# A change to a kernel

A Trainium2 kernel in raw Bass. Each change is traced through the code before it is run; then its result is given, and at the end why.

## The inputs

From the reference program:

~~~python
D_MODEL = 1024
BATCH = 1
SEQ = 512
DEPTH = 1
DEC_BATCH = 1
DEC_SEQ = 1024
PAST_LEN = 128
D_RNN = 1280
N_LRU_BLOCKS = 8
LRU_BLOCK = D_RNN // N_LRU_BLOCKS
LRU_C = 8.0
LRU_CONV_W = 4
LRU_CONV_PAD = (2, 1)
HEAD_DIM = 128
N_HEADS = D_MODEL // HEAD_DIM
N_KV_HEADS = 2
GROUP = N_HEADS // N_KV_HEADS
WINDOW = 128
BLOCK = 128
N_BUCKETS = 32
MAX_DISTANCE = 128
Q_DIM = N_HEADS * HEAD_DIM
KV_DIM = N_KV_HEADS * HEAD_DIM
D_FF = 3 * D_MODEL
FFN_CONV_W = 3
FFN_CONV_PAD = (1, 1)
ALPHA = (2.0 * DEPTH) ** 0.25
BETA = (8.0 * DEPTH) ** -0.25
LN_EPS = 1e-5
NEG_INF = -1e30
SPLIT_SIZES = (D_RNN, D_RNN, Q_DIM, KV_DIM, KV_DIM, D_MODEL, D_MODEL)
SPLIT_IDX = tuple(sum(SPLIT_SIZES[:i + 1]) for i in range(len(SPLIT_SIZES) - 1))
D_IN = sum(SPLIT_SIZES)
V_OFF = 2 * D_RNN + Q_DIM + KV_DIM
kernel_name = "hybrid_rglru_swa_encoder"
~~~

The reference program's inputs, by name, type and shape:

~~~text
x_prompt: float32 [1, 512, 1024]
x_sample: float32 [1, 1024, 1024]
rel_table: float32 [32, 8]
w_in: float32 [1, 1024, 6144]
b_in: float32 [1, 6144]
w_lru_conv: float32 [1, 4, 1280]
b_lru_conv: float32 [1, 1280]
w_rg_a: float32 [1, 2, 8, 160, 160]
b_rg_a: float32 [1, 2, 8, 160]
w_rg_x: float32 [1, 2, 8, 160, 160]
b_rg_x: float32 [1, 2, 8, 160]
lru_lambda: float32 [1, 2, 1280]
w_lru_out: float32 [1, 1280, 1024]
attn_sink: float32 [1, 8]
w_attn_out: float32 [1, 1024, 1024]
w_o: float32 [1, 1024, 1024]
b_o: float32 [1, 1024]
ln1_g: float32 [1, 1024]
ln1_b: float32 [1, 1024]
w_up: float32 [1, 1024, 6144]
b_up: float32 [1, 6144]
w_ffn_conv: float32 [1, 3, 6144]
b_ffn_conv: float32 [1, 6144]
w_down: float32 [1, 3072, 1024]
b_down: float32 [1, 1024]
ln2_g: float32 [1, 1024]
ln2_b: float32 [1, 1024]
~~~

## The kernel

This version passes the check below. Parts that the changes do not touch are left out, as marked.

~~~python
import math
from contextlib import ExitStack, contextmanager
import numpy as np
import concourse.bass as bass
from concourse import mybir
F32 = mybir.dt.float32
F32R = mybir.dt.float32r
ALU = mybir.AluOpType
ACT = mybir.ActivationFunctionType
P = 128
D_MODEL = 1024
KD = D_MODEL // P
D_RNN = 1280
BLOCKS = 8
BLOCK_CH = D_RNN // BLOCKS
REST = BLOCK_CH - P
HALF = P // REST
RT = BLOCKS + BLOCKS // HALF
# ... lines 19 to 25 left out
CH = 512
# ... lines 27 to 34 left out
SEQS = (1024, 512)
NAMES = ("x_sample", "x_prompt")
TMAX = max(SEQS)
# ... lines 38 to 54 left out
QKV_GROUP = ((0, 1, 2, 3, 1, 0), (0, 1, 0, 1, 0, 1))
# ... lines 56 to 69 left out
def first_slab(q, phase):
    return q * SLABS_SEQ + FIRST[phase]
# ... lines 72 to 93 left out
def build(nc, A, out):
    ctx = ExitStack()
    with ctx:
# ... lines 97 to 105 left out
        def part(start):
# ... lines 107 to 136 left out
        X = [wide, narrow]
# ... lines 138 to 144 left out
        tau = [[place(f"tau{n}{i}", [P, TMAX]) for i in range(2)] for n in range(2)]
# ... lines 146 to 178 left out
        YR = [[place(f"YR{n}", [P, RT - BLOCKS, TMAX], F32R) for n in "HL"], narrow_yr]
# ... lines 180 to 194 left out
        HL = place("HL", [P, FG, TMAX], F32R)
# ... lines 196 to 221 left out
        part(at_w)
        x_tok = [place(f"x_tok{i}", [P, SLAB])[:, 0:D_MODEL] for i in range(4)]
        part(at_gs)
        x1 = [place(f"x1{i}", [P, CH]) for i in range(2)]
        ps = ctx.enter_context(nc.psum_tensor("ps", [P, 8, CH], F32))
        def scratch(name, shape, dtype=F32):
            return nc.dram_tensor(name, shape, dtype).ap()
        w_split = scratch("w_split", (SLABS_SEQ, P, 2, SLAB))
        gs_dram = scratch("gs_dram", (BLOCKS, 96, GATEW))
# ... lines 231 to 238 stand in the diff
        def sem(name):
            return ctx.enter_context(nc.semaphore(name))
        class PerSeq:
            every = []
            def __init__(self, name):
                self.sem = sem(name)
                PerSeq.every.append(self.sem)
            def __getitem__(self, q):
                return self.sem
        def of_each(name):
            return [sem(f"{name}_{q}") for q in range(len(SEQS))]
# ... lines 250 to 258 left out
        slab_done = sem("slab_done")
# ... lines 260 to 277 left out
        gate_evac = of_each("gate_evac")
# ... lines 279 to 281 left out
        rest_moved = of_each("rest_moved")
# ... lines 283 to 287 left out
        scan_done = of_each("scan_done")
        y_ready = of_each("y_ready")
        y_stored = of_each("y_stored")
# ... lines 291 to 304 left out
        pt_split = PerSeq("pt_split")
        attn_full = PerSeq("attn_full")
# ... lines 307 to 312 stand in the diff
        gate_loaded = [PerSeq(f"gate_loaded{i}") for i in range(2)]
        z_stored = [PerSeq(f"z_stored{i}") for i in range(2)]
# ... lines 315 to 345 left out
        class Order:
            def __init__(self, eng, s):
                self.eng, self.sem, self.count, self.turns = eng, s, 0, 0
            def __call__(self, ins):
                self.count += 1
                ins.then_inc(self.sem, 1)
                self.eng.wait_ge(self.sem, self.turns + self.count)
# ... lines 353 to 361 left out
        def end_phase(eng, number, wait=True):
            eng.drain().then_inc(phase_end, 1)
            if wait:
                eng.wait_ge(phase_end, 3 * number)
# ... lines 366 to 376 left out
        REST_TILE = HALF
# ... lines 378 to 386 left out
        slab_at = {e: i for i, e in enumerate(order_lru)}
# ... lines 388 to 393 left out
        def group_free(eng, q, p):
            if p >= (2 + AHEAD if q else 2):
                last = proj_order[p - 2]
                if last[0] == "u":
                    eng.wait_ge(raw_read[q], channel_at[last[1:]] + 1)
                else:
                    eng.wait_ge(proj_evac[q], gelu_at[last] + 1)
        def feature_tile(h, jj):
            return BLOCKS + h if jj == REST_TILE else HALF * h + jj
        def behind_gates(h, jj):
            at = slab_at[("gates", h, jj)] + 1
            out = []
            while at < len(order_lru) and order_lru[at][0] != "gates":
# ... lines 407 to 409 left out
        phases = ["lru", "attn", "mlp"]
        def out_row(q, tt):
            last = SEQS[q] // P - 1
            if tt in (0, last):
                return raw[0][:, 0:D_MODEL]
            return raw[1][:, 0:D_MODEL] if tt == last - 1 else acc[:, tt - 1, :]
        def out_sem(q, tt):
# ... lines 417 to 422 stand in the diff
            return 4 if is_short(T) else 2
        def gate_bank(i, T):
            return 4 + i % 4 if is_short(T) else 4 + 2 * (i % 2)
        def stack_rests(eng, q, T, h, jj):
            eng.wait_ge(u_split[q], channel_at[(h, REST_TILE)] + 1)
            rows = slice(REST * jj, REST * (jj + 1))
            for n, src in enumerate((ur_head, ur_tail, ur_head)):
                eng.dma_start(u_stack[REST * n:REST * (n + 1), 0:T].bitcast(F32), src[rows, 0:T].bitcast(F32)).then_inc(stack_moved[q], 16)
        def move_rest_gates(eng, q, T, h, jj):
            eng.wait_ge(gate_evac[q], 5 * (HALF * h + jj + 1) + gate_banks(T))
            for m in range(4):
                eng.dma_start(sigr[m][REST * jj:REST * (jj + 1), 0:T],
                              sig_rest[REST * m:REST * (m + 1), 0:T]).then_inc(rest_moved[q], 16)
        def square(d, T):
            if is_short(T):
                return sq[:, d * T:(d + 1) * T]
            return (sq, sig_rest)[d][:, 0:T]
# ... lines 440 to 447 stand in the diff
                def load(s, slot, src, width=D_MODEL):
                    sp.wait_ge(split_done, s + 1)
                    sp.dma_start(raw[slot][:, 0:width], src).then_inc(raw_in[slot], 16)
                def save(s, slot, width=D_MODEL):
                    sp.wait_ge(split_done, s + 3)
                    sp.dma_start(w_split[s, :, :, 0:width], slabs[0][slot][:, :, 0:width].bitcast(F32)).then_inc(
                        w_saved[slot] if slot < 5 else wo_saved, 16)
# ... lines 455 to 479 stand in the diff
                        save(n - 2, n % 2, width_of[n - 2])
# ... lines 481 to 486 stand in the diff
                        stack_rests(sp, 0, T, 1, 0)
                blk = BLOCKS - 1
                def two_at_a_time(phase, array, width, width_ahead, between=lambda: None):
                    s0 = first_slab(0, phase)
                    for k in range(2):
                        load(s0 + k, k, array[k, :, :], width)
                        save(s0 + k - 2, k, width_ahead)
                        if phase == "attn" and order_lru[s0 + k - 2][0] == "gates":
                            sp.dma_start(gs_dram[blk, :, :], gs[:, :].bitcast(F32)).then_inc(gs_saved, 16)
                    between()
                    with sp.Fori(0, SLABS[phase] // 2 - 1) as i:
                        for k in range(2):
# ... lines 499 to 513 stand in the diff
                s0 = first_slab(0, "w_o")
                for n in range(KD):
                    load(s0 + n, n % 2, A["w_out"][n, :, :])
                    save(s0 + n - 2, slot_of(0, "w_o", n - 2) if n >= 2 else n)
                s0 = first_slab(0, "mlp")
# ... lines 519 to 521 left out
                with sp.Fori(0, NG - 1) as i:
# ... lines 523 to 527 left out
                for slot in range(5):
                    sp.wait_ge(w_saved[slot], 16 * TOTAL[0][slot])
                sp.wait_ge(wo_saved, 16 * 6)
                sp.wait_ge(gs_saved, 16 * BLOCKS)
                T = SEQS[1]
                mlp_end = first_slab(0, "mlp") + 12 * (NG - 1) + 3
                last_gates = None
                for n, (kind, h, jj) in enumerate(order_lru):
                    s = first_slab(1, "lru") + n
                    if n < 4:
                        if n == 3:
                            sp.wait_ge(x_split, 2 * KD)
# ... lines 540 to 542 left out
                    fetch(free, n, slot_of(1, "lru", n), width_of[n])
                    if kind == "gates":
                        blk = HALF * h + jj
                        if blk:
# ... lines 547 to 552 stand in the diff
                            store_y(sp, 1, T, h, jj - 2)
                    if (kind, h, jj) == ("g", 1, 0):
                        stack_rests(sp, 1, T, 1, 0)
                for phase, width in (("attn", D_MODEL), ("y_lru", SLAB), ("y_attn", D_MODEL)):
                    for n in range(SLABS[phase]):
                        free = first_slab(1, phase) + n - 4 + 3
# ... lines 559 to 561 left out
                        if (phase, n) in WITH:
                            k = WITH.index((phase, n))
                            sp.wait_ge(phase_end, 3 * end_of(1, "attn"))
                            fetch(free, FIRST["w_o"] + k, slot_of(1, "w_o", k))
                fetch(first_slab(1, "mlp") - SLABS["w_o"] - 4 + 3, FIRST["w_o"] + 6, slot_of(1, "w_o", 6))
                fetch(first_slab(1, "w_o") + 2, FIRST["w_o"] + 7, slot_of(1, "w_o", 7))
                s0 = first_slab(1, "mlp")
                for n in range(12):
                    if n == 1:
                        sp.wait_ge(res_taken[1], T // P - 2)
                    if n == 2:
                        sp.wait_ge(res_taken[1], T // P)
# ... lines 574 to 580 left out
            def _(pool):
                order = Order(pool, pool_step)
                pool.sem_inc(split_done, 2)
                def split(s, slot, landed, width, saves):
                    pool.wait_ge(raw_in[slot], landed)
                    pool.wait_ge(slab_done, s + 1)
# ... lines 587 to 601 left out
                if True:
                    q, T = 0, SEQS[0]
                    s0 = first_slab(q, "lru")
                    gate = 0
# ... lines 606 to 622 left out
                    for k in range(KD):
                        pool.wait_ge(raw_in[k % 2], landed(s0, k // 2, 0))
                        if k < 2:
                            pool.wait_ge(slab_done, first_slab(q, "y_lru") + SLABS["y_lru"] + 2)
                        elif k < 6:
                            pool.wait_ge(slab_done, s0 + 2)
# ... lines 629 to 632 left out
                        pool.tensor_tensor(tail, raw[k % 2][:, 0:D_MODEL], head.bitcast(F32), ALU.subtract).then_inc(split_done, 1)
                        pool.wait_ge(split_done, s0 + k + 3)
                    s0 = first_slab(q, "mlp")
                    def split_mlp(s, n, landed, free, saves):
                        slot = SLOT[n]
                        pool.wait_ge(raw_in[n % 2], landed)
                        pool.wait_ge(slab_done, free)
# ... lines 640 to 643 left out
                        pool.tensor_tensor(half(0, slot, 1)[:, 0:D_MODEL], raw[n % 2][:, 0:D_MODEL],
                                           half(0, slot, 0)[:, 0:D_MODEL].bitcast(F32), ALU.subtract).then_inc(split_done, 1)
# ... lines 646 to 661 left out
                for k in range(KD):
                    x_q, head, tail = (z[:, k, 0:T] for z in (x_in[q], *X[q]))
                    pool.wait_ge(x_head_done, KD * q + k + 1)
                    pool.tensor_tensor(tail, x_q, head.bitcast(F32), ALU.subtract).then_inc(x_split, 1)
# ... lines 666 to 671 left out
            def _(pe):
                pe.sem_inc(slab_done, 2)
# ... lines 674 to 685 left out
                def slab_in(q, phase, n, g=0):
                    if q == 0:
                        pe.wait_ge(split_done, first_slab(q, phase) + 12 * g + n + 3)
# ... lines 689 to 694 left out
                def project(group, T, phase, n, nk=KD, rhs=x_rhs, ready=None, g=0):
                    slab_in(q, phase, n, g)
                    product(group, T, nk, slab_lhs(slot_of(q, phase, n)), rhs, ready).then_inc(slab_done, 1)
                for q, T in enumerate(SEQS):
# ... lines 699 to 703 left out
                    def gates(h, jj):
# ... lines 705 to 707 left out
                        if q:
                            pe.wait_ge(stack_in, 16 * (BLOCKS + blk + 1))
# ... lines 710 to 713 left out
                        for m in range(5):
                            first = gate_bank(5 * blk + m, T)
                            pe.wait_ge(gate_evac[q], 5 * blk + m + 1)
# ... lines 717 to 725 left out
                            last.then_inc(gate_full[q] if m < 4 else slab_done, 1)
# ... lines 727 to 736 left out
                    for m in range(EARLY):
                        if m < 2:
                            group_free(pe, q, 20 + m)
                        else:
                            pe.wait_ge(gate_evac[q], 41 if m == 2 else 40 + gate_banks(T) - 1 if is_short(T) else 42)
                        project(m, T, "attn", m)
                    end_phase(pe, end_of(q, "lru"), wait=False)
# ... lines 744 to 749 left out
                    for kv in range(KV):
# ... lines 751 to 791 left out
                        def mixture_gates(n, side):
# ... lines 793 to 806 left out
                            if per_block == 2 or side == 1:
                                last.then_inc(slab_done, 1)
# ... lines 809 to 849 left out
                    s0 = first_slab(q, "y_lru")
                    def y_rhs(t, kk, c):
                        if kk < BLOCKS:
# ... lines 853 to 860 stand in the diff
                        slab_in(q, "y_lru", m)
                        y_product(m, range(BLOCKS))
                    for m in range(2):
                        y_product(m, range(BLOCKS, RT)).then_inc(slab_done, 1)
                    for m in range(2, KD):
                        pe.wait_ge(prod_taken[q], m + 1)
                        slab_in(q, "y_lru", m)
                        y_product(m, range(RT)).then_inc(slab_done, 1)
                    pe.wait_ge(at_in[q], 32 * (KD // 2))
                    for m in range(KD):
                        pe.wait_ge(prod_taken[q], KD + m + 1)
                        project(m % 2, T, "y_attn", m, KD, lambda t, kk, c: AT[q][t][:, kk, c * CH:(c + 1) * CH])
                    s0 = first_slab(q, "w_o")
                    nt = T // P
                    TH = T // 2
# ... lines 876 to 902 left out
                    for tt in range(nt // 2, nt):
# ... lines 904 to 908 left out
                        for k in range(KD):
                            last = mixed_out(tt, k)
                            if tt == nt - 1:
                                last.then_inc(slab_done, 1)
# ... lines 913 to 925 left out
                    def up_half(n, side):
                        at = side * TH
                        dst = ps[:, 2 * n + at // CH, at % CH:at % CH + TH]
# ... lines 929 to 941 left out
                    def down_part(g, tt, kk):
                        pair = (tt + 2) % 4
                        pe.wait_ge(h_split[q], FG * g + kk + 1)
# ... lines 945 to 951 left out
                    def down(g, first):
                        for kk in range(FG):
                            for tt in range(first):
# ... lines 955 to 960 left out
                                if tt == nt - 1:
                                    last.then_inc(slab_done, 1)
                                elif kk == FG - 1:
                                    last.then_inc(down_full[q], 1)
                        for tt in range(first, nt):
# ... lines 966 to 969 left out
                            for kk in range(FG):
                                last = down_part(g, tt, kk)
                                if tt == nt - 1:
                                    last.then_inc(slab_done, 1)
# ... lines 974 to 979 left out
                    up_half(0, 1).then_inc(slab_done, 1)
                    up_half(1, 1).then_inc(slab_done, 1)
# ... lines 982 to 1001 left out
            def _(act):
                order = Order(act, act_step)
                A1 = nc.scalar.activation
# ... lines 1005 to 1009 left out
                def load_x(q, first=0, end=KD // 2):
                    for i in range(first, end):
                        act.dma_start(x_in[q][:, 2 * i:2 * i + 2, 0:SEQS[q]],
                                      A[f"xT{q}"][2 * i:2 * i + 2, :, :].rearrange("k p t -> p k t")).then_inc(x_landed[i], 16)
                def head_of_x(q, k):
                    act.wait_ge(x_landed[k // 2], 16 * (q + 1))
                    A1(X[q][0][:, k, 0:SEQS[q]], x_in[q][:, k, 0:SEQS[q]], ACT.Copy).then_inc(x_head_done, 1)
                load_x(0, 0, 2)
                act.dma_start(cols[:, :], A["cols"]).then_inc(cols_in, 16)
                load_x(0, 2)
                act.dma_start(onehot[:, :], A["onehot"]).then_inc(consts_in, 16)
# ... lines 1021 to 1027 stand in the diff
                            head_of_x(0, k)
                        act.wait_ge(cols_in, 16)
                        act.wait_ge(consts_ready, 2)
                        A1(lam_t[1], lam_t[0], ACT.Exp, scale=-1.0).then_inc(exp_lam, 1)
                    def make_constants():
                        act.wait_ge(rel_mm, 1)
                        A1(rel_row[:, :], ps[0:HEADS, 7, :], ACT.Copy).then_inc(rel_evac, 1)
# ... lines 1035 to 1038 left out
                    s0 = first_slab(q, "lru")
                    def take_projection(e, dst, func, b):
                        n = proj_at[e]
                        act.wait_ge(slab_done, s0 + slab_at[e] + 3)
                        A1(dst, psum(group_of(q, n), T), func, bias=b).then_inc(proj_evac[q], 1)
                    def take_channels(h, jj):
                        e, k = ("u", h, jj), HALF * h + jj
                        tile = feature_tile(h, jj)
                        act.wait_ge(slab_done, s0 + slab_at[e] + 3)
                        if jj < REST_TILE and k >= 2:
                            act.wait_ge(input_gated[q], 5 * ((k - 2) // HALF) + (k - 2) % HALF + 1)
                        A1((ur[h] if jj == REST_TILE else u[jj % 2])[:, 0:T], psum(group_of(q, proj_at[e]), T), ACT.Identity,
                           scale=col("conv_w", 2 * RT + tile), bias=conv_c[:, tile:tile + 1]).then_inc(conv_begun[q], 1)
                    def take_gelu(h, jj):
                        last = 5 * (h - 1) + HALF if jj == REST_TILE else side_user(h, jj, T)
                        if last is not None and last >= 0:
                            act.wait_ge(y_ready[q], last + 2)
                        take_projection(("g", h, jj), gelu_gr[:, 0:T] if jj == REST_TILE else side(gelu_g, jj, T),
                                        ACT.Gelu_apprx_tanh, col("b_g", feature_tile(h, jj)))
                    def take(kind, h, jj):
                        take_channels(h, jj) if kind == "u" else take_gelu(h, jj)
# ... lines 1060 to 1066 stand in the diff
                            A1(r[d], r[d], ACT.Exp, scale=decay_p[:, bass.ds(d * RT + tile, 1)]).then_inc(decay_done[q], 1)
                        for d in range(2):
                            act.wait_ge(decay_done[q], 6 * n + d + 3)
                            if d and jj < REST_TILE and not is_short(T):
                                act.wait_ge(rest_moved[q], 64 * (HALF * h + jj + 2))
                            A1(square(d, T), r[d], ACT.Square).then_inc(decay_done[q], 1)
                    def roots(h, jj):
                        n = 5 * h + jj
                        for d in range(2):
                            act.wait_ge(q_ready[q], 2 * n + d + 1)
                            A1(tau[n % 2][d][:, 0:T], tau[n % 2][d][:, 0:T], ACT.Sqrt).then_inc(root_done[q], 1)
                    if q:
                        act.wait_ge(out_stored[1], 16 * out_count(0)[1])
                    take("u", 0, REST_TILE)
# ... lines 1081 to 1088 left out
                    for h in range(2):
                        for jj in range(HALF):
                            blk = HALF * h + jj
                            last = side_user(h, jj, T)
                            for m in range(4):
                                act.wait_ge(gate_full[q], 4 * blk + m + 1)
                                if last is not None:
                                    act.wait_ge(scan_done[q], 2 * last + 4)
                                A1(side(sig[m], jj, T), gate_psum(5 * blk + m, T), ACT.Sigmoid,
                                   bias=col("b_gate", 8 * m + blk)).then_inc(gate_evac[q], 1)
                            act.wait_ge(slab_done, s0 + slab_at[("gates", h, jj)] + 3)
                            act.wait_ge(rest_moved[q], 64 * (blk + 1))
                            if h and jj == 0:
                                roots(0, REST_TILE)
                            A1(sig_rest[:, 0:T], gate_psum(5 * blk + 4, T), ACT.Sigmoid,
                               bias=col("b_gate_rest", blk)).then_inc(gate_evac[q], 1)
# ... lines 1105 to 1108 left out
                            act.wait_ge(gate_evac[q], 5 * blk + 2 + gate_banks(T))
# ... lines 1110 to 1123 left out
                        act.wait_ge(rest_moved[q], 64 * (HALF * h + HALF + 1))
# ... lines 1125 to 1130 left out
                    def evict(kv, n):
                        g = 6 * kv + n
                        act.wait_ge(slab_done, first_slab(q, "attn") + KV_AT[kv] + n + 3)
# ... lines 1134 to 1138 left out
                        src = psum(QKV_GROUP[kv][n], T)
# ... lines 1140 to 1148 left out
                    act.wait_ge(raw_read[q], RT)
                    act.wait_ge(input_gated[q], RT - 1)
                    for n in range(2):
                        evict(0, n)
                    store_y(act, q, T, 1, REST_TILE)
                    end_phase(act, end_of(q, "lru"))
                    act.sem_inc(up_evac[q], 2)
                    s0 = first_slab(q, "attn")
                    nb = T // P
                    per_block = 2 // len(chunks(T))
                    def mix_gate(m, slab, src):
                        act.wait_ge(slab_done, slab + 3)
                        if m >= 2:
                            act.wait_ge(mix_stored[m % 2][q], 16 * (m // 2))
                        A1(mix_out[m % 2][:, 0:T], src, ACT.Identity, bias=col("b_mix", m)).then_inc(mix_taken[q], 1)
                    def load_gate(i):
                        act.dma_start(gate_in[q][i % 2][:, 0:T], gate_dram[q][i, :, :]).then_inc(gate_loaded[i % 2][q], 16)
# ... lines 1166 to 1171 stand in the diff
                        act.wait_ge(rel_stored, 16)
                        act.dma_start(bias[:, :, :], bass.AP(rel_dram.tensor, kv * GROUP * P * RELW + P - 1,
                                                             [[RELW - 1, P], [P * RELW, GROUP], [1, BAND]])).then_inc(bias_in[q], 16)
# ... lines 1175 to 1182 left out
                        def exps(n):
# ... lines 1184 to 1191 left out
                            A1(stat[:, 12:16], stat[:, 16:20], ACT.Exp).then_inc(exp_done[q], 1)
                        def fills(n):
                            return [MIX_AT[kv] + f for f in range(n * per_block, min(FILLS[kv], (n + 1) * per_block))]
                        def heads_of(n):
# ... lines 1196 to 1200 left out
                            for i in range(hi - lo):
                                act.wait_ge(probs_turned[q], before + i + 1)
                                A1(PTH[:, i, :], ps[:, 4 + i, :], ACT.Copy).then_inc(pt_head[q], 1)
# ... lines 1204 to 1210 left out
                            A1(AOH[blk % 3][:, :], ps[:, 7, :], ACT.Copy).then_inc(ao_head[q], 1)
                        def store(n):
                            blk = kv * nb + n
                            act.wait_ge(ao_split[q], blk + 1)
                            for dst, src in ((ah_dram[q], AOH), (al_dram[q], AOL)):
                                act.dma_start(dst[GROUP * kv:GROUP * (kv + 1), :, n * P:(n + 1) * P].rearrange("h p t -> p h t"),
                                              src[blk % 3][:, :].bitcast(F32).rearrange("p (h t) -> p h t", h=GROUP)).then_inc(ao_stored[blk % 3][q], 16)
                        exps(0)
                        for n in range(nb):
# ... lines 1220 to 1222 left out
                            for m in fills(n):
                                store_mix_gate(m)
# ... lines 1225 to 1241 stand in the diff
                                          src[q][2 * i:2 * i + 2, :, :].rearrange("k p t -> p k t")).then_inc(at_in[q], 16)
                    def sigmoid(i):
                        act.wait_ge(gate_loaded[i % 2][q], 16 * (i // 2 + 1))
                        A1(gate_in[q][i % 2][:, 0:T], gate_in[q][i % 2][:, 0:T], ACT.Sigmoid).then_inc(gate_ready[q], 1)
# ... lines 1246 to 1265 left out
                    TH = T // 2
                    def load_x_tok(tt):
                        act.dma_start(x_tok[tt % 4], A[f"x{q}"][tt * P:(tt + 1) * P, :]).then_inc(x_tok_in[tt % 4][q], 16)
                    for tt in range(4):
                        if tt % 2 == 0:
                            act.wait_ge(slab_done, s0 + 1 + tt // 2)
# ... lines 1272 to 1288 left out
                    for tt in range(nt):
# ... lines 1290 to 1294 left out
                        A1(ln_stat(tt % 4)[:, 2:3], ln_stat(tt % 4)[:, 1:2], ACT.Sqrt).then_inc(std_ready[q], 1)
# ... lines 1296 to 1298 left out
                    for dst, name in ((g1_row, "ln1_g"), (b1_row, "ln1_b"), (down_row, "b_down")):
                        act.dma_start(dst[:, :], A[name].partition_broadcast(P)).then_inc(rows_in[q], 16)
# ... lines 1301 to 1303 left out
                    with act.Fori(0, NG) as g:
                        for n in range(FG):
                            for k, dst in enumerate((v_raw, g_raw)):
                                act.wait_ge(slab_done, s0 + 12 * g + 2 * n + k + 3)
# ... lines 1308 to 1311 left out
                            A1(g_conv[:, 0:T], g_conv[:, 0:T], ACT.Gelu_apprx_tanh).then_inc(gelu_done[q], 1)
# ... lines 1313 to 1323 left out
                    for tt in range(nt):
# ... lines 1325 to 1327 left out
                        A1(stat[:, 2:3], stat[:, 4:5], ACT.Sqrt, scale=1.0 / D_MODEL, bias=eps).then_inc(std2[q], 1)
# ... lines 1329 to 1339 left out
            def _(dve):
# ... lines 1341 to 1344 left out
                def tell(ins, s, value):
                    ins.then_inc(s, 1)
                    dve.wait_ge(s, value)
# ... lines 1348 to 1383 left out
                for q, T in enumerate(SEQS):
# ... lines 1385 to 1392 left out
                    def convolve(h, jj):
                        number, tile = channel_at[(h, jj)], feature_tile(h, jj)
                        dst = ur[h] if jj == REST_TILE else u[jj % 2]
                        src = psum(group_of(q, proj_at[("u", h, jj)]), T)
                        dve.wait_ge(conv_begun[q], number + 1)
                        order(V.tensor_tensor(dst[:, 0:2], dst[:, 0:2], edge_l[:, 2 * tile:2 * tile + 2], ALU.subtract))
                        order(V.tensor_tensor(dst[:, T - 1:T], dst[:, T - 1:T], edge_r[:, tile:tile + 1], ALU.subtract))
                        for k, to, at in ((1, slice(1, T), slice(0, T - 1)), (0, slice(2, T), slice(0, T - 2)),
                                          (3, slice(0, T - 1), slice(1, T))):
                            ins = V.scalar_tensor_tensor(out=dst[:, to], in0=src[:, at], scalar=col("conv_w", RT * k + tile),
# ... lines 1403 to 1407 left out
                    def split_channels(h, jj):
                        src, head, tail = (ur[h], ur_head, ur_tail) if jj == REST_TILE else (u[jj % 2], u_head, u_tail)
# ... lines 1410 to 1412 left out
                    def decay_steps(h, jj, r, i, chan):
# ... lines 1414 to 1416 left out
                        for d in range(2):
                            dve.wait_ge(decay_done[q], 6 * n + 5 + d)
                            tau_d = tau[n % 2][d][:, 0:T]
                            tell(V.scalar_tensor_tensor(out=tau_d, in0=square(d, T), scalar=1.0, in1=tau_d, op0=ALU.add, op1=ALU.mult),
                                 q_ready[q], 2 * n + d + 1)
                    def recur(h, jj, r, i, gate, between=lambda: None):
                        n = 5 * h + jj
                        tau_j = [t[:, 0:T] for t in tau[n % 2]]
                        for d in range(2):
                            dve.wait_ge(root_done[q], 2 * n + d + 1)
                            order(V.tensor_tensor(i[d], i[d], tau_j[d], ALU.mult))
                            o, a, b = (z if d == 0 else z[:, ::-1] for z in (tau_j[d], r[d], i[d]))
                            tell(V.tensor_tensor_scan(o, a, b, 0.0, ALU.mult, ALU.add), scan_done[q], 2 * n + d + 3)
# ... lines 1430 to 1440 stand in the diff
                    if q == 0:
                        convolution_constants()
                        log_sigmoid_of_lambda()
                    convolve(0, REST_TILE)
                    split_channels(0, REST_TILE)
# ... lines 1446 to 1448 left out
                    for h in range(2):
                        for jj in range(HALF):
                            blk = HALF * h + jj
                            if blk < BLOCKS - 1 and blk != HALF:
                                dve.wait_ge(slab_done, s0 + slab_at[("gates", h, jj)] + 3)
                                split_channels((blk + 1) // HALF, (blk + 1) % HALF)
                            dve.wait_ge(gate_evac[q], 5 * blk + 5 + gate_banks(T) - 1)
# ... lines 1456 to 1461 left out
                            if jj < HALF - 1 and blk + 2 < BLOCKS:
                                convolve((blk + 2) // HALF, (blk + 2) % HALF)
                        dve.wait_ge(rest_moved[q], 64 * (HALF * h + HALF + 1))
                        r_i = [z[:, 0:T] for z in sigr]
                        decay_steps(h, REST_TILE, r_i[0:2], r_i[2:4], ur[h])
                        if h == 0:
                            convolve(1, 1)
                        recur(h, REST_TILE, r_i[0:2], r_i[2:4], gelu_gr[:, 0:T], split_next if h == 0 else (lambda: None))
                    end_phase(dve, end_of(q, "lru"))
                    if q:
                        dve.wait_ge(cleared, 1)
                        dve.drain()
# ... lines 1474 to 1479 stand in the diff
                            vps = ps[:, TURN_BANK[kv]:TURN_BANK[kv] + T // CH, :].rearrange("p a b -> p (a b)")
                            vh, vl = (z[:, 0:nb, :].rearrange("p a b -> p (a b)") for z in (VH, VL))
                            order(V.tensor_copy(vh, vps))
# ... lines 1483 to 1489 stand in the diff
                            if kv:
                                dve.wait_ge(scores_full[q], GROUP * nb)
                            dve.wait_ge(qkv_evac[q], g + 1)
                            order(V.tensor_copy(hd, qkv[g % 2][:, 0:T]))
                            tell(V.tensor_tensor(tl, qkv[g % 2][:, 0:T], hd.bitcast(F32), ALU.subtract),
# ... lines 1495 to 1531 left out
                        def tails_of(n):
# ... lines 1533 to 1535 left out
                            for i in range(hi - lo):
                                dve.wait_ge(pt_head[q], before + i + 1)
                                tell(V.tensor_tensor(PTL[:, i, :], ps[:, 4 + i, :], PTH[:, i, :].bitcast(F32), ALU.subtract),
# ... lines 1539 to 1542 left out
                            tell(V.tensor_tensor(AOL[blk % 3][:, :], ps[:, 7, :], AOH[blk % 3][:, :].bitcast(F32), ALU.subtract),
                                 ao_split[q], blk + 1)
                        shift(0)
                        for n in range(nb):
                            normalise(n)
# ... lines 1548 to 1554 stand in the diff
                        dve.wait_ge(gate_ready[q], m + 1)
                        if q == 0 and m >= 2:
                            dve.wait_ge(z_stored[m % 2][q], 16 * (m // 2))
                        gated = z_kept[m] if q else z_out[q][m % 2]
                        tell(V.tensor_tensor(gated[:, 0:T], psum(m % 2, T), gate_in[q][m % 2][:, 0:T], ALU.mult),
                             prod_taken[q], m + 3)
                    s0 = first_slab(q, "y_attn")
                    for m in range(KD):
                        mixed = gate_in[q][m % 2][:, 0:T]
                        dve.wait_ge(slab_done, s0 + m + 3)
                        dve.wait_ge(gate_ready[q], KD + m + 1)
                        tell(V.tensor_tensor(mixed, psum(m % 2, T), mixed, ALU.mult), prod_taken[q], KD + m + 3)
# ... lines 1567 to 1587 left out
                    TH = T // 2
# ... lines 1589 to 1592 left out
                    def add_residual(tt):
                        if tt < nt - 1:
                            dve.wait_ge(mixed_full[q], tt + 1)
                        else:
                            dve.wait_ge(slab_done, s0 + KD + 2)
# ... lines 1598 to 1633 left out
                    def pair(g, n):
# ... lines 1635 to 1646 left out
                        if n == 0:
                            dve.wait_ge(slab_done, s0 + 12 * g + 2)
# ... lines 1649 to 1651 left out
                    def wait_down(g, tt):
                        if tt < nt - 1:
                            dve.wait_ge(down_full[q], (nt - 1) * g + tt + 1)
                        else:
                            dve.wait_ge(slab_done, s0 + 12 * g + 14)
# ... lines 1657 to 1724 left out
def kernel(**inputs):
# ... lines 1726 to 1737 left out
    gates = np.concatenate([a["w_rg_a"][0], a["w_rg_x"][0]])
# ... lines 1739 to 1789 left out
~~~

## The check

Each version is built for the chip and then run in the instruction-level simulator with its race detector on. The run must end, and the outputs must be finite and agree with the reference within bounds. A version can fail by a data race, a semaphore race, a deadlock, NaN or inf, wrong values, a read of memory that it has not written, or a refusal by the build. The simulator fills memory that was never written with NaN and refuses most reads of bytes that still belong to an earlier tile. The race detector takes semaphore waits and drains, with what follows from them, as order. Queue order serves between TensorE's matmuls and transposes, except in the row-tile case below; on another engine it does not order a compute instruction's write after an earlier compute instruction's read, whatever the distance. It also counts as data races, when nothing orders them, two engines on one PSUM bank and 32-partition quadrant, reads included; two matmuls from different row tiles of one tiling mode into one bank and quadrant; and two Pool instructions in which different Q7 cores both read or both write the same 16 partitions, the cores being counted from each operand's start partition. A wait on an engine's compute instruction covers its earlier compute instructions. Most reads of SBUF or PSUM bytes last written under another tensor's name are refused, padding included.

## Change 1, to the kernel above

~~~diff
--- before.py
+++ after.py
@@ -231,8 +231,7 @@
         rel_rows = scratch("rel_rows", (HEADS, RELW))
         rel_dram = nc.dram_tensor("rel_dram", (HEADS, P, RELW), F32).ap()
         gate_dram = [scratch(f"gate_dram{q}", (16, P, T)) for q, T in enumerate(SEQS)]
-        yh_dram = [scratch(f"yh_dram{q}", (RT, P, T)) for q, T in enumerate(SEQS)]
-        yl_dram = [scratch(f"yl_dram{q}", (RT, P, T)) for q, T in enumerate(SEQS)]
+        y_dram = [scratch(f"y_dram{q}", (RT, P, T)) for q, T in enumerate(SEQS)]
         ah_dram = [scratch(f"ah_dram{q}", (HEADS, P, T)) for q, T in enumerate(SEQS)]
         al_dram = [scratch(f"al_dram{q}", (HEADS, P, T)) for q, T in enumerate(SEQS)]
         z_dram = scratch("z_dram", (KD, P, SEQS[0]))
@@ -307,6 +306,8 @@
         ao_head = PerSeq("ao_head")
         ao_split = PerSeq("ao_split")
         ao_stored = [PerSeq(f"ao_stored{i}") for i in range(3)]
+        y_head = PerSeq("y_head")
+        y_split = PerSeq("y_split")
         at_in = PerSeq("at_in")
         y_in = [PerSeq(f"y_in{i}") for i in range(RT // 2)]
         gate_ready = PerSeq("gate_ready")
@@ -417,6 +418,8 @@
             return out_stored[0 if tt in (0, SEQS[q] // P - 1) else 1]
         def out_count(q):
             return 2 * (q + 1), sum(T // P - 2 for T in SEQS[:q + 1])
+        def y_tile(q, t, k, T):
+            return X[q][t][:, k, 0:T] if k < BLOCKS else YR[q][t][:, k - BLOCKS, 0:T]
         def end_of(q, phase):
             return q * len(phases) + phases.index(phase) + 1
         def gate_banks(T):
@@ -440,8 +443,7 @@
         def store_y(eng, q, T, h, jj):
             tile, number = feature_tile(h, jj), 5 * h + jj
             eng.wait_ge(y_ready[q], number + 2)
-            eng.dma_start(yh_dram[q][tile, :, :], tau[number % 2][1][:, 0:T]).then_inc(y_stored[q], 16)
-            eng.dma_start(yl_dram[q][tile, :, :], tau[number % 2][0][:, 0:T]).then_inc(y_stored[q], 16)
+            eng.dma_start(y_dram[q][tile, :, :], tau[number % 2][0][:, 0:T]).then_inc(y_stored[q], 16)
         with nc.Block() as block:
             @block.sync
             def _(sp):
@@ -455,25 +457,27 @@
                 def fetch(free, s, slot, width=D_MODEL):
                     sp.wait_ge(slab_done, free)
                     sp.dma_start(slabs[1][slot][:, :, 0:width].bitcast(F32), w_split[s, :, :, 0:width]).then_inc(w_landed[slot], 16)
+                def stack_second(q, T, h):
+                    sp.wait_ge(slab_done, first_slab(q, "lru") + slab_at[("gates", h, 0)] + 3)
+                    stack_rests(sp, q, T, h, 1)
                 def moves_of_block(q, T, h, jj):
-                    if jj == 0:
-                        sp.wait_ge(slab_done, first_slab(q, "lru") + slab_at[("gates", h, jj)] + 3)
-                        stack_rests(sp, q, T, h, jj + 1)
-                        if h:
-                            sp.wait_ge(scan_done[q], 2 * REST_TILE + 4)
+                    if h and jj == 0:
+                        sp.wait_ge(scan_done[q], 2 * REST_TILE + 4)
                     move_rest_gates(sp, q, T, h, jj)
                     if jj:
                         stack_rests(sp, q, T, h, jj + 1)
                 T = SEQS[0]
                 width_of = [GATEW if e[0] == "gates" else D_MODEL for e in order_lru]
                 for n, (kind, h, jj) in enumerate(order_lru):
-                    if kind == "gates" and jj:
-                        moves_of_block(0, T, h, jj - 1)
                     if kind == "gates":
                         load(n, n % 2, A["w_gate"][HALF * h + jj, :, :], GATEW)
                         sp.dma_start(gs_raw[:, :], A["w_gate_rest"][HALF * h + jj, :, :]).then_inc(stack_in, 16)
                     else:
                         load(n, n % 2, A["w_" + kind][feature_tile(h, jj), :, :])
+                    if kind == "gates" and jj > 1:
+                        moves_of_block(0, T, h, jj - 1)
+                    if kind == "gates" and jj == 1:
+                        stack_second(0, T, h)
                     if n == 2:
                         sp.wait_ge(x_landed[KD // 2 - 1], 16)
                     if n >= 2:
@@ -481,6 +485,8 @@
                         if order_lru[n - 2][0] == "gates":
                             blk = HALF * order_lru[n - 2][1] + order_lru[n - 2][2]
                             sp.dma_start(gs_dram[blk, :, :], gs[:, :].bitcast(F32)).then_inc(gs_saved, 16)
+                    if kind == "gates" and jj == 1:
+                        moves_of_block(0, T, h, 0)
                     if kind == "gates" and jj > 1:
                         store_y(sp, 0, T, h, jj - 2)
                     if (kind, h, jj) == ("g", 1, 0):
@@ -499,15 +505,12 @@
                             load(s0 + 2 * i + k + 2, k, array[2 * i + k + 2, :, :], width)
                             save(s0 + 2 * i + k, k, width)
                 def load_y(q, T):
-                    sp.wait_ge(y_stored[q], 32 * (RT + 1))
+                    sp.wait_ge(y_stored[q], 16 * (RT + 1))
                     sp.wait_ge(slab_done, first_slab(q, "y_lru") + 2)
-                    for i in range(BLOCKS // 2):
-                        for dst, src in zip(X[q], (yh_dram, yl_dram)):
-                            for k in (2 * i, 2 * i + 1):
-                                sp.dma_start(dst[:, k, 0:T].bitcast(F32), src[q][k, :, :]).then_inc(y_in[i][q], 16)
+                    for k in range(BLOCKS):
+                        sp.dma_start(X[q][1][:, k, 0:T].bitcast(F32), y_dram[q][k, :, :]).then_inc(y_in[k // 2][q], 16)
                     if q:
-                        for dst, src in zip(YR[q], (yh_dram, yl_dram)):
-                            sp.dma_start(dst[:, :, 0:T].bitcast(F32), src[q][BLOCKS:RT, :, :].rearrange("k p t -> p k t")).then_inc(y_in[4][q], 16)
+                        sp.dma_start(YR[q][1][:, :, 0:T].bitcast(F32), y_dram[q][BLOCKS:RT, :, :].rearrange("k p t -> p k t")).then_inc(y_in[4][q], 16)
                 two_at_a_time("attn", A["w_qkv_mix"], D_MODEL, D_MODEL)
                 two_at_a_time("y_lru", A["w_lru"], SLAB, D_MODEL, lambda: load_y(0, T))
                 two_at_a_time("y_attn", A["w_attn"], D_MODEL, SLAB)
@@ -547,6 +550,8 @@
                             sp.wait_ge(slab_done, last_gates + 3)
                         last_gates = s
                         sp.dma_start(gs[:, :].bitcast(F32), gs_dram[blk, :, :]).then_inc(stack_in, 16)
+                        if jj == 1:
+                            stack_second(1, T, h)
                         if jj:
                             moves_of_block(1, T, h, jj - 1)
                         if jj > 1:
@@ -853,8 +858,7 @@
                             return x_rhs(t, kk, c)
                         return YR[q][t][:, kk - BLOCKS, c * CH:(c + 1) * CH]
                     def y_ready_of(kk):
-                        if kk % 2 == 0:
-                            pe.wait_ge(y_in[kk // 2][q], 64 if kk < BLOCKS else 32)
+                        pe.wait_ge(y_split[q], kk + 1)
                     def y_product(m, part):
                         return product(m % 2, T, RT, slab_lhs(slot_of(q, "y_lru", m)), y_rhs, y_ready_of, part)
                     for m in range(2):
@@ -1021,7 +1025,7 @@
                 act.dma_start(rel_tab[:, :], A["rel_tab"]).then_inc(consts_in, 16)
                 act.dma_start(ident[:, :], A["ident"]).then_inc(consts_in, 16)
                 for q, T in enumerate(SEQS):
-                    for s, n in ((gate_evac, gate_banks(T)), (rest_moved, 64), (y_stored, 32)):
+                    for s, n in ((gate_evac, gate_banks(T)), (rest_moved, 64), (y_stored, 16)):
                         act.sem_inc(s[q], n)
                     if q == 0:
                         for k in range(KD):
@@ -1060,7 +1064,7 @@
                     def decays(h, jj, r):
                         n, tile = 5 * h + jj, feature_tile(h, jj)
                         for d in range(2):
-                            act.wait_ge(y_stored[q], 32 * n)
+                            act.wait_ge(y_stored[q], 16 * n)
                             A1(tau[n % 2][d][:, 0:T], r[d], ACT.Tanh, scale=decay_n[:, bass.ds(d * RT + tile, 1)]).then_inc(decay_done[q], 1)
                         for d in range(2):
                             act.wait_ge(decay_done[q], 6 * n + d + 1)
@@ -1166,6 +1170,10 @@
                     def store_mix_gate(m):
                         act.wait_ge(mix_taken[q], m + 1)
                         act.dma_start(gate_dram[q][m, :, :], mix_out[m % 2][:, 0:T]).then_inc(mix_stored[m % 2][q], 16)
+                    def heads_of_y(part):
+                        for k in part:
+                            act.wait_ge(y_in[k // 2][q], 32 if k < BLOCKS else 16)
+                            A1(y_tile(q, 0, k, T), y_tile(q, 1, k, T).bitcast(F32), ACT.Copy).then_inc(y_head[q], 1)
                     for kv in range(KV):
                         if kv:
                             act.wait_ge(scores_out[q], GROUP * nb * kv)
@@ -1225,17 +1233,18 @@
                             if n:
                                 store(n - 1)
                         store(nb - 1)
+                    heads_of_y(range(RT if q else BLOCKS))
                     for k in range(3):
                         act.wait_ge(ao_stored[k][q], 32 * ((KV * nb - k + 2) // 3))
                     for k in range(2):
                         act.wait_ge(mix_stored[k][q], 16 * 8)
                     act.wait_ge(act_step, order.count)
                     end_phase(act, end_of(q, "attn"))
-                    for dst, src in zip(YR[q], (yh_dram, yl_dram)) if q == 0 else ():
-                        act.dma_start(dst[:, :, 0:T].bitcast(F32), src[q][BLOCKS:RT, :, :].rearrange("k p t -> p k t")).then_inc(y_in[4][q], 16)
                     if q == 0:
+                        act.dma_start(YR[q][1][:, :, 0:T].bitcast(F32), y_dram[q][BLOCKS:RT, :, :].rearrange("k p t -> p k t")).then_inc(y_in[4][q], 16)
                         load_gate(0)
                         load_gate(1)
+                        heads_of_y(range(BLOCKS, RT))
                     def load_attention(i):
                         for dst, src in zip(AT[q], (ah_dram, al_dram)):
                             act.dma_start(dst[:, 2 * i:2 * i + 2, 0:T].bitcast(F32),
@@ -1430,11 +1439,7 @@
                         order(V.tensor_tensor(tau_j[0], tau_j[0], tau_j[1], ALU.add))
                         between()
                         dve.wait_ge(proj_evac[q], gelu_at[("g", h, jj)] + 1)
-                        order(V.tensor_tensor(tau_j[0], tau_j[0], gate, ALU.mult))
-                        dve.wait_ge(y_stored[q], 32 * (n + 1))
-                        order(V.tensor_copy(tau_j[1].bitcast(F32R), tau_j[0]))
-                        tell(V.tensor_tensor(tau_j[0].bitcast(F32R), tau_j[0], tau_j[1], ALU.subtract),
-                             y_ready[q], n + 2)
+                        tell(V.tensor_tensor(tau_j[0], tau_j[0], gate, ALU.mult), y_ready[q], n + 2)
                     def split_next():
                         dve.wait_ge(slab_done, s0 + slab_at[("gates", 1, 0)] + 3)
                         split_channels(1, 1)
@@ -1474,6 +1479,11 @@
                     for s, n in ((prod_taken, 2), (mix_split, 2), (conv_done, 2), (down_added, 1)):
                         dve.sem_inc(s[q], n)
                     nb = T // P
+                    def tails_of_y(part):
+                        for k in part:
+                            dve.wait_ge(y_head[q], k + 1)
+                            tell(V.tensor_tensor(y_tile(q, 1, k, T), y_tile(q, 1, k, T).bitcast(F32),
+                                                 y_tile(q, 0, k, T).bitcast(F32), ALU.subtract), y_split[q], k + 1)
                     for kv in range(KV):
                         def split_values():
                             dve.wait_ge(v_turned[q], kv + 1)
@@ -1483,7 +1493,7 @@
                             tell(V.tensor_tensor(vl, vps, vh.bitcast(F32), ALU.subtract), v_split[q], kv + 1)
                         if kv == 0:
                             split_values()
-                            dve.wait_ge(y_stored[q], 32 * (RT + 1))
+                            dve.wait_ge(y_stored[q], 16 * (RT + 1))
                         for n in range(1, 6):
                             g = 6 * kv + n
                             hd, tl = (QH[:, n - 2, 0:T], QL[:, n - 2, 0:T]) if n >= 2 else (KH[:, 0:T], KL[:, 0:T])
@@ -1548,7 +1558,10 @@
                             if n + 1 < nb:
                                 shift(n + 1)
                             tails_of(n)
+                    tails_of_y(range(RT if q else BLOCKS))
                     end_phase(dve, end_of(q, "attn"))
+                    if q == 0:
+                        tails_of_y(range(BLOCKS, RT))
                     s0 = first_slab(q, "y_lru")
                     for m in range(KD):
                         dve.wait_ge(slab_done, s0 + m + 3)
~~~

### Trace

1. Hunks in order.
 - `yh_dram`/`yl_dram` become one `y_dram`. `y_head` and `y_split` are new PerSeq semaphores. `y_tile` indexes X or YR.
 - `store_y` issues one DMA, from `tau[number % 2][0]`, +16 on `y_stored`.
 - sp: `stack_second` is split out, and load, moves and save are reordered for gates.
 - `load_y` fills only `X[q][1]` (and `YR[1][1]`). `y_in` then counts 32 per pair and 16 for the rests.
 - sp, second sequence: `stack_second(1, T, h)` before the moves.
 - PE: `y_ready_of` waits on `y_split`.
 - ACT: `y_stored` preset 16, `decays` waits `16 * n`, `heads_of_y` is new, and the YR load for q=0 is a single DMA.
 - DVE: `recur` loses the head/tail split and a `y_stored` wait. `tails_of_y` is new, and the total wait becomes `16 * (RT + 1)`.

2. Totals. HALF = 128 // 32 = 4 and RT = 8 + 2 = 10. The preset is 16 and ten stores add 160, so the end is 176 = `16 * (RT + 1)`. `load_y` and DVE's wait before the QH/QL writes both ask for 176. For `y_in[0..3]`, two DMAs each give 32. `y_in[4]` gets one DMA, 16. All agree with `heads_of_y`.

3. Who writes the bytes PE reads? DMA writes `X[q][1][:, k]`. ACT waits `y_in`, copies to `X[q][0][:, k]` and increments `y_head`. DVE waits `y_head >= k+1`, subtracts in place and increments `y_split`. PE waits `y_split >= kk+1` for kk = 0, 7 and 9. Does the ACT write to `X[q][0]` meet PE's old reads of x? sp issued the DMA after `slab_done >= first_slab(q, "y_lru") + 2`, which with the preset of 2 means every attention slab. ACT inherits that through `y_in`. The operands are SBUF, with the F32R output form of `head_of_x`, so they are legal for both engines.

4. Does `heads_of_y` before `end_phase` hang for q=0? It needs `load_y(0)`, behind loads and saves that wait for `split_done` of the last attention slabs, and those follow PE's attention slabs. ACT has already taken its mixture gates and turned probabilities by then, so PE has no pending need of ACT. `YR[0]` stays after the phase end: ACT loads and copies k = 8, 9 there, and DVE follows after its own `end_phase`. For q=1 the place of `load_y` relative to the `phase_end` wait under `WITH` is left out, so nothing is concluded there.

5. sp reordering, q=0. At gates jj=1 the order is now load, `stack_second`, save of n-2, then `moves_of_block(h, 0)`. `stack_second` keeps the wait on gates (h,0) before rewriting `u_stack`. For h=1, `scan_done >= 2*4 + 4 = 12` still precedes the write of `sigr`. At jj=2 and 3 the load goes earlier. Its `split_done >= n+1` covers slab n-2, so `gs_raw` is free if the previous gates entry is at least two back. `order_lru` itself is left out. Nothing printed in the reorder closes a cycle.

6. tau reuse. `decays(n)` writes `tau[n % 2]`, last read by store n-2 and by DVE's recurrence n-2. The wait `y_stored >= 16 * n` equals the preset plus stores 0..n-2, and those stores follow `y_ready`. By count this is the right number. The question left is whether the count can be reached only by those stores.

7. The old recurrence contained `dve.wait_ge(y_stored[q], 32 * (n + 1))`: preset plus all stores 0..n-1, before `y_ready` for n. As buffer protection it asked more than needed, since store n-1 reads the other parity. It did make every earlier store complete before store n could be issued, because `store_y` waits `y_ready >= n + 2`. The diff removes it. The new `tell(... tau_j[0], gate ...)` has only `proj_evac` in front.

8. Run n = 0, 1, 2 for h=0, q=0. Store 0 is issued by sp at gates jj=2, `y_stored` standing at 16. Store 1 is issued at gates jj=3, after `moves_of_block(0, T, 0, 2)`, whose `gate_evac` wait asks only that ACT has evacuated block 2, and after `y_ready >= 3`. What precedes `y_ready` 3? `root_done` for n=1 and `decays(1)`, which waited `16 * 1`, the preset alone. So none of these waits holds store 1 behind store 0. ACT's `decays(2)`, after block 2's evacuation, waits for 32. If store 1 is issued before store 0 has landed, the value can climb 16 to 32 through a mix of store 0's and store 1's increments.

9. Could another edge close this? If ACT issued `decays(2)` before `roots(0, 1)`, `y_ready` for n=1 would hang on the wait. The full placement of `roots` is left out. Printed lines do put `roots(0, REST_TILE)` ahead of block 4's last evacuation, while the decays of n=5 come after it, so roots n precedes decays n+1 at least there. There `decays(4)` asked for 64, stores 0..2; whether stores 3 and 4 may overlap before `decays(5)` asks for 80 is open. The issuing lines for stores 2 to 4 are left out.

10. Does being on one queue order the two stores? The Trainium skill's DMA page says completion is not FIFO per issuing engine. It also says that with two DMAs in flight on one semaphore a threshold can pass before the first has landed, and asks for one semaphore per in-flight slot. The kernel keeps parity semaphores such as `mix_stored[m % 2]` and `z_stored[m % 2]` for this. `y_stored` is a single semaphore with intermediate waits.

11. Consequence, if stores 0 and 1 overlap: `decays(2)` may overwrite `tau[0][0]` while store 0 still reads it. The ambiguous wait itself is the earlier thing to be reported, and a data race on tau follows from it.

12. Weighing. The new y path through `y_in`, `y_head` and `y_split` holds, and so do the totals. The removed DVE wait held each store on `y_stored` behind all earlier ones, and without it intermediate waits can be met by different increments. The forecast is a semaphore race at the first `decays` waits. The remaining doubt is the unseen placement of `roots` and of the middle stores.

Verdict before the run: it fails with a semaphore race (chance of passing: 22 in 100).

### Result

The version failed with a semaphore race.

~~~text
SemaphoreRace: SP (I-338) increments semaphore 175:y_stored_0 from 96 to 112 and is not ordered after Activation (I-13352)'s wait for it >= 96, which can be met by Activation (I-13324) (incremented it to 96) and also by this update: on hardware the wait may pass after either.
~~~

## Trying a fix

Steps 7 and 8 found it. The wait for 96 is `16 * n` in `decays` at n = 6: preset 16 and stores 0 to 4. SP's 96 to 112 is store 5, (1, 0), no longer held behind store 4. Restoring the wait in `recur`, rescaled, orders every store.

~~~diff
--- before.py
+++ after.py
@@ -1440,4 +1440,5 @@
                         between()
                         dve.wait_ge(proj_evac[q], gelu_at[("g", h, jj)] + 1)
+                        dve.wait_ge(y_stored[q], 16 * (n + 1))
                         tell(V.tensor_tensor(tau_j[0], tau_j[0], gate, ALU.mult), y_ready[q], n + 2)
                     def split_next():
~~~

`y_ready` for n now follows a count of `16 * (n + 1)`, the preset and stores 0 to n-1, so store n comes after every increment that `decays(n + 1)` counts. The passing kernel had this dependency, and `store_y` keeps its place behind load, moves and save, so a new cycle is unlikely. The larger risk is a hidden fault in the new head and tail path, above all the unprinted place of `load_y` for q=1 against the `phase_end` wait. Chance of passing: 73 in 100.

The patched version passed the check.

The pass confirms that the restored wait clears the semaphore race; no other fault shows, and the patched version was not run on a chip. It cures the fault: store n is issued only after store n-1 has landed. It gives up the overlap of neighbouring stores, and it also holds back the gate multiply. The single DMA and the later head and tail split stay. A `y_stored` semaphore per parity is another possible mend, which was not run.

## Why change 1 failed

For a wait for at least a count, an increment it did not count is safe when it is ordered after the wait, or after the increments that the wait counted. The rule agrees with the message and with the Trainium skill's DMA page, on DMAs in flight that share a semaphore. Before the change, DVE's `32 * (n + 1)` wait gave the second order.

On a chip the n = 6 Tanh could overwrite `tau[0][0]` while store 4 still reads it. The stored y could then be wrong (not run).

The trace in hindsight. Steps 7 and 10 decided it: the removed wait serialised the stores, and `y_stored` is shared by stores in flight.

Step 12 misplaces the event: "at the first `decays` waits". The reported wait is the one at n = 6, with stores 4 and 5.

Steps 8 and 11 work the case of stores 0 and 1 at `decays(2)`. No message shows that pair, and step 9 leaves the placement of `roots` open. Step 9's pair, stores 3 and 4, is not reported either. Step 10 asks about two stores on one queue, but the reported pair is not on one: by the message, the increment to 96 is Activation's and the increment to 112 is SP's. The line that issues store 4 is left out.

The counts of steps 2, 6 and 7 recount correctly. The patched version passed, which settles for the check the doubts left in steps 4 and 5 on `load_y` and the reordered SP moves. Step 11's race on tau is the consequence of the same fault, not a second one.

To carry over. When a change deletes a computation together with the semaphore wait inside it, check whether that wait also kept later DMAs on the same semaphore from starting. If intermediate values of that semaphore are awaited elsewhere, each needs every later store held back until the awaited ones land, or until the wait itself has passed.
